# A change to a kernel

A Trainium2 kernel in Tile. Each change is traced through the code before it is run; then its result is given, and at the end why.

## The inputs

From the reference program:

~~~python
D_MODEL = 1024
BATCH = 1
SEQ = 512
DEPTH = 2
ATT_HEADS = 8
ATT_KV_GROUPS = 2
ATT_HPG = ATT_HEADS // ATT_KV_GROUPS
HEAD_DIM = 64
D_ATT = ATT_HEADS * HEAD_DIM
D_KV = ATT_KV_GROUPS * HEAD_DIM
N_BRANCH = 3
CMP_LEN = 32
CMP_STRIDE = 16
CMP_HIDDEN = 256
SLC_BLOCK = 64
SLC_TOPN = 16
WINDOW = 512
Q_BLOCK = 128
SEL_FORCE = 1.0e4
REL_BUCKETS = 32
REL_MAX_DIST = 128
GMLP_GROUPS = 4
GMLP_GROUP_DIM = 64
D_GMLP = GMLP_GROUPS * GMLP_GROUP_DIM
GMLP_CHUNK = 128
SSM_HEADS = 4
SSM_HEAD_DIM = 64
D_SSM = SSM_HEADS * SSM_HEAD_DIM
SSM_GROUPS = 2
SSM_STATE = 128
SSM_CONV = 4
SSM_CHUNK = 256
D_XBC = D_SSM + 2 * SSM_GROUPS * SSM_STATE
D_MIX = D_ATT + D_GMLP + D_SSM
D_ATT_IN = D_ATT + 6 * D_KV + ATT_HEADS * N_BRANCH
D_GMLP_IN = 2 * D_GMLP
D_SSM_IN = D_SSM + D_XBC + SSM_HEADS
D_IN = D_ATT_IN + D_GMLP_IN + D_SSM_IN
D_FF = 2816
N_SUB = 3
ALPHA = (2 * DEPTH) ** 0.25
BETA = (8 * DEPTH) ** -0.25
LN_EPS = 1e-5
_first_inputs = first_inputs
D_MIX_2 = D_MODEL
def setup_inputs(seed=0):
    out = dict(first_inputs(seed))
    for name, value in second_inputs(seed + 1).items():
        if name != "x":
            out[name + "_2"] = value
    return out
def setup_inputs(seed=0):
    import zlib
    import numpy as np
    out = dict(_drawn_inputs(seed))
    spreads = {}
    factors = {'dn_norm_g_2': 5.558, 'sc_norm_g_2': 3.063, 'norm2_g_2': 2.956, 'final_norm_g_2': 2.863}
    for name, (base, spread) in spreads.items():
        noise = np.random.default_rng([zlib.crc32(name.encode()), seed]).standard_normal(out[name].shape)
        drawn = base * np.exp(spread * noise) if base else spread * noise
        out[name] = __import__('jax').numpy.asarray(drawn.astype(out[name].dtype))
    for name, factor in factors.items():
        out[name] = (out[name] * factor).astype(out[name].dtype)
    return out
~~~

## The kernel

This version passes the check below. Parts that the changes do not touch are left out, as marked.

~~~python
import itertools
from contextlib import ExitStack
import numpy as np
import concourse.bass as bass
import concourse.tile as tile
from concourse import mybir
from concourse.masks import make_identity, make_upper_triangular
F32 = mybir.dt.float32
F32R = mybir.dt.float32r
BF16 = mybir.dt.bfloat16
AF = mybir.ActivationFunctionType
ALU = mybir.AluOpType
# ... lines 13 to 15 left out
D = 1024
KC = D // 128
T = 512
NT = T // 128
DFF = 2816
NF = DFF // 128
DEPTH = 2
# ... lines 23 to 28 left out
def bucket_onehot():
# ... lines 30 to 32 left out
    b = np.where(d < 16, d, np.minimum(large, 31))
# ... lines 34 to 37 left out
class Net:
    def __init__(self, ctx, tc, A):
        self.tc, self.nc, self.A = tc, tc.nc, A
# ... lines 41 to 43 left out
        self.rawp = pool("rawp", 2)
        self.wsp = pool("wsp", 3)
        self.small = pool("small", 4)
        self.pg = pool("pg", 3, space=PSUM)
        self.pa = pool("pa", 5, space=PSUM)
# ... lines 49 to 54 left out
        self.ident = self.const.tile([128, 128], F32, name="ident")
        make_identity(nc, self.ident)
# ... lines 57 to 66 left out
    def gbank(self, name="g"):
        return self.pg.tile([128, 512], F32, tag="g", name=name)
    def abank(self, name="a"):
        return self.pa.tile([128, 512], F32, tag="a", name=name)
    def split(self, hi, lo, src, eng=None):
        self.last_copy = self.nc.scalar.copy(hi, src)
        self.last_rest = (eng or self.nc.vector).tensor_tensor(lo, src, hi.bitcast(F32), op=ALU.subtract)
    def rsqrt(self, out, var, eps, scale=1.0):
# ... lines 75 to 77 left out
        self.nc.gpsimd.tensor_scalar(t[:p, :n], var, scale, eps, op0=ALU.mult, op1=ALU.add)
# ... lines 79 to 84 left out
    def load_columns(self, pool, part):
        nc, A = self.nc, self.A
# ... lines 87 to 96 left out
        for g, names in enumerate(groups):
# ... lines 98 to 109 left out
            nc.tensor.transpose(ps[:, :r], rows[:r, :], self.ident[:r, :r])
# ... lines 111 to 114 left out
    def ada_init(self, pool):
        nc, A = self.nc, self.A
        rows = pool.tile([KC, 128], F32, name="crow")
        nc.scalar.dma_start(rows, A["c"].rearrange("o (k p) -> (o k) p", p=128))
        ps = self.abank("cps")
        nc.tensor.transpose(ps[:, :KC], rows, self.ident[:KC, :KC])
# ... lines 121 to 125 left out
        tag, bufs = self.adabuf
        raw = pool.tile([128, D], F32, tag=tag, name="adaraw", bufs=bufs)
# ... lines 128 to 130 left out
    def ada_all(self, items, pool):
        at = [(*i, kc) for i in items for kc in range(KC)]
        ahead = self.ada_load(*at[0], pool)
        for n, (l, s, kind, kc) in enumerate(at):
            raw, last = ahead, kc == KC - 1
            if n + 1 < len(at) and not (last and kind == 2):
# ... lines 137 to 143 left out
            if last:
# ... lines 145 to 148 left out
    def ada_vector(self, l, s, kind, acc, pool):
        nc, A = self.nc, self.A
# ... lines 151 to 153 left out
        else:
            w = 1.0 if s == 1 else 0.5
            gw = self.rows.tile([128, D], F32, tag="gw", name="gw", bufs=2)
# ... lines 157 to 162 left out
            for h in range(2):
# ... lines 164 to 167 left out
                nc.vector.scalar_tensor_tensor(gw[:, sl], ps, w, brow[:, sl], op0=ALU.mult, op1=ALU.add)
            self.mod[l, s, 2] = gw
    def mod_column(self, l, s, kind, acc):
        nc = self.nc
        ps = self.abank("adaps")
# ... lines 173 to 181 left out
        hi = self.base.tile([128, KC, T], F32R, tag="b", name="hThi")
        lo = self.base.tile([128, KC, T], F32R, tag="b", name="hTlo")
        return hi, lo
    def to_hT(self, hT, src, pair, scale, bias, pool):
        nc = self.nc
        hi, lo = hT
        t0 = pair * 256
        for k2 in range(KC // 2):
            ps = self.abank("tps")
            for j in range(2):
                kc = 2 * k2 + j
                for t in range(2):
                    nc.tensor.transpose(ps[:, j * 256 + t * 128:j * 256 + (t + 1) * 128],
                                        src(pair * 2 + t, kc), self.ident)
            h_hi = hi[:, 2 * k2:2 * k2 + 2, t0:t0 + 256]
            h_lo = lo[:, 2 * k2:2 * k2 + 2, t0:t0 + 256]
            if bias is not None:
                h32 = pool.tile([128, 2, 256], F32, tag="t2", name="h32", bufs=self.nt2)
                for j in range(2):
                    kc = 2 * k2 + j
                    p = ps[:, j * 256:(j + 1) * 256]
                    nc.scalar.activation(h_hi[:, j, :], p, AF.Identity, scale=scale[:, kc:kc + 1], bias=bias[:, kc:kc + 1])
                    nc.vector.tensor_scalar(h32[:, j, :], p, scale[:, kc:kc + 1], bias[:, kc:kc + 1], op0=ALU.mult, op1=ALU.add)
                eng = nc.gpsimd if k2 % 2 else nc.vector
                eng.tensor_tensor(h_lo, h32, h_hi.bitcast(F32), op=ALU.subtract)
            else:
                for j in range(2):
                    kc = 2 * k2 + j
                    p = ps[:, j * 256:(j + 1) * 256]
                    nc.scalar.activation(h_hi[:, j, :], p, AF.Copy, scale=scale[:, kc:kc + 1])
                    nc.vector.scalar_tensor_tensor(h_lo[:, j, :], p, scale[:, kc:kc + 1], h_hi[:, j, :].bitcast(F32),
                                                   op0=ALU.mult, op1=ALU.subtract)
    def raw_cols(self, w, c0, n):
        raw = self.rawp.tile([128, KC, n], F32, tag="raw", name="raw")
        self.nc.sync.dma_start(raw, w[:, c0:c0 + n].rearrange("(k p) n -> p k n", p=128))
        return raw
    def split_w(self, src, place=None, eng=None):
        shp = list(src.shape)
        if place is None:
            hi = self.wsp.tile(shp, F32R, tag="hi", name="whi")
            lo = self.wsp.tile(shp, F32R, tag="lo", name="wlo")
        else:
            hi, lo = place
        self.split(hi, lo, src, eng)
        return hi, lo
    def places(self, pool, tags):
        def place(k):
            tag, bufs = tags[k]
            return pool.tile([128, 512], F32R, tag=tag, name="wx", bufs=bufs)
        return place
    def gemm_T(self, ps, w, hT, m=128, ts=slice(0, T)):
        for kc in range(KC):
            self.mm3(ps[:, ts], w[0][:, kc, :m], w[1][:, kc, :m], hT[0][:, kc, ts], hT[1][:, kc, ts], kc == 0, kc == KC - 1)
    def gemm_T_first(self, jobs, hT):
        for p in range(2):
            for ps, w in jobs:
                self.gemm_T(ps, w, hT, ts=slice(p * 256, p * 256 + 256))
    def gemm_rows(self, g32, nch, w, tick, pool, finish, place, order=None, gw=None, gtags=(), tail=4, geng=None):
        nc = self.nc
        banks = [[self.gbank("acc0") if t < 3 else self.abank("acc0"), self.abank("acc1")] for t in range(NT)]
        held = []
        order = order or list(range(nch // 2))
        for n2, c2 in enumerate(order):
            raw = self.rawp.tile([128, 2, D], F32, tag="raw", name="raw2")
            nc.sync.dma_start(raw, w[c2 * 256:(c2 + 1) * 256, :].rearrange("(c p) n -> p c n", p=128))
            for j in range(2):
                c, n = 2 * c2 + j, 2 * n2 + j
                if gw is not None:
                    nc.vector.tensor_tensor(raw[:, j, :], raw[:, j, :], gw(), op=ALU.mult)
                k = 4 * (n - (nch - tail))
                if k >= 0:
                    hh = [self.split_w(raw[:, j, h * 512:(h + 1) * 512], [place(k + 2 * h), place(k + 2 * h + 1)]) for h in range(2)]
                    ww = [h[0] for h in hh], [h[1] for h in hh]
                else:
                    ww = [[a[:, 0:512], a[:, 512:1024]] for a in self.split_w(raw[:, j, :])]
                tag, bufs = gtags[n - nch + 2] if gtags and n >= nch - 2 else ("t2", self.nt2)
                ghi, glo = [pool.tile([128, T], F32R, tag=tag, name="g" + k, bufs=bufs) for k in ("hi", "lo")]
                with self.tc.issue_after(self.last_copy.ins):
                    self.split(ghi, glo, g32(c), geng)
                held.append((n, ghi, glo, *ww))
                if n < nch - tail:
                    self._rows_mm(banks, held.pop(), range(NT), nch)
                tick()
        for t in range(NT):
            for h in held:
                self._rows_mm(banks, h, (t,), nch)
            finish(t, banks[t])
    def _rows_mm(self, banks, held, ts, nch):
        c, ghi, glo, whi, wlo = held
        for t in ts:
            a, b = ghi[:, t * 128:(t + 1) * 128], glo[:, t * 128:(t + 1) * 128]
            for h in range(2):
                self.mm3(banks[t][h], a, b, whi[h], wlo[h], c == 0, c == nch - 1)
    def half_sums(self, hT, pool):
        nc = self.nc
        quarter = lambda t, k, n: t[:, 4 * k:4 * k + 4, 256 * n:256 * n + 256]
        ta = self.base.tile([128, 4, 4, 256], F32R, tag="b", name="ta")
        t = {"t1": (ta[:, 0], ta[:, 1]), "t2": (ta[:, 2], ta[:, 3])}
        for nm in ("t3", "t4"):
            t[nm] = tuple(pool.tile([128, 4, 256], F32R, tag="T", name=nm, bufs=4) for _ in range(2))
        for z in range(2):
            sl = slice(2 * z, 2 * z + 2)
            def b(k, n, eng):
                o = pool.tile([128, 2, 256], F32, tag="g", name="bq", bufs=NF)
                eng.tensor_tensor(o, *[quarter(x, k, n)[:, sl].bitcast(F32) for x in hT], op=ALU.add)
                return o
# ... lines 288 to 300 left out
        A = {(j, k): raw[:, 4 * k:4 * k + 4, 128 * j:128 * j + 128] for j in range(2) for k in range(2)}
# ... lines 302 to 325 left out
    def seven_products(self, loads, rhs, pool):
# ... lines 327 to 333 left out
        gens, slots = {}, {}
        def prepare(s):
            if 2 * s >= 7 * n:
                return
            hi = self.wsp.tile([128, 2, 4, 128], F32R, tag="hi", name="whi")
            lo = self.wsp.tile([128, 2, 4, 128], F32R, tag="lo", name="wlo")
            for j in range(2):
# ... lines 341 to 343 left out
                if m == 0:
                    load(i + 1)
                    gens[i] = self.seven(raws.pop(i), pool)
                    next(gens[i])
# ... lines 348 to 353 left out
        for k in range(7 * n):
# ... lines 355 to 358 left out
            ps = (self.abank if k % 2 else self.gbank)("s")[:, L]
            w, h = slots.pop(k), rhs[m]
# ... lines 361 to 365 left out
            elif m == 1:
                add(u1[:, L], pu[:, L])
            elif m == 2:
                add(pu[:, R], pu[:, L])
            elif m == 3:
                add(u2[:, R], pu[:, R])
            elif m == 4:
                add(u2[:, L], u2[:, R])
            elif m == 5:
                add(u2[:, R], u2[:, R])
                add(pu[:, R], pu[:, R])
            elif m == 6:
# ... lines 378 to 381 left out
    def ffn(self, hT, w1, w3, w2, pool, tick, finish, late, gw=None, gtags=(("sq", 4),) * 2):
        nc = self.nc
        g32 = []
# ... lines 385 to 389 left out
        jobs = [(self.gbank("p"), half(r, j, nc.gpsimd)) for r, j in ((r1, 0), (r1, 1), (r3, 0))]
# ... lines 391 to 395 left out
        for j in range(2):
# ... lines 397 to 401 left out
            else:
                p = self.gbank("p")
                self.gemm_T(p, w, hT)
            next(steps)
            g = gtile()
            nc.vector.tensor_tensor(g, s, p, op=ALU.mult)
            g32.append(g)
            tick(0)
        next(steps)
        for i, u in enumerate(steps):
# ... lines 412 to 415 left out
            else:
                for k in range(2):
                    g = gtile()
                    nc.gpsimd.tensor_tensor(g, s[k], u[k], op=ALU.mult)
                    g32.append(g)
            tick(0)
        n = itertools.count()
        self.adabuf = ("T", 4)
        def rows_tick():
            tick(1)
            if next(n) in (2, 3, 10, 11, 12, 13, 14):
                next(late, None)
        self.gemm_rows(lambda c: g32[c], NF, w2, rows_tick, pool, finish, self.places(pool, [("g", NF)] * 16), gw=gw, gtags=gtags, geng=nc.gpsimd)
    def ln_rows(self, l, s, tile_of):
        gb = []
        for nm in ("ln_g", "ln_b"):
            for h in range(2):
                r = tile_of()
                self.nc.sync.dma_start(r, self.A[nm][l, s:s + 1, h * 512:(h + 1) * 512].partition_broadcast(128))
                gb.append(r)
# ... lines 436 to 471 left out
    def mod_cols(self, l, s, prev):
        nc = self.nc
        sh, sc = self.mod[l, s, 0], self.mod[l, s, 1]
        if prev is None:
# ... lines 476 to 489 left out
        nc, A = self.nc, self.A
# ... lines 491 to 511 left out
    def gelu2(self, out, x, pool, w):
# ... lines 513 to 517 left out
        nc.scalar.activation(t, t, AF.Tanh, scale=GC0 * GC1)
# ... lines 519 to 536 left out
    def conv(self, ps, taps, bias, pool, name):
# ... lines 538 to 543 left out
        if bias is None:
            nc.scalar.activation(y, ps, AF.Copy, scale=taps[-1])
        else:
            nc.scalar.activation(y, ps, AF.Identity, scale=taps[-1], bias=bias)
# ... lines 548 to 551 left out
    def mixer1_consts(self, l):
        nc, A = self.nc, self.A
# ... lines 554 to 560 left out
        c["ng"] = mp.tile([128, 2], F32, name="m1ng")
        nc.vector.tensor_scalar(c["ng"], self.col("ssm_norm_g", l * 2, 2), 0.5, None, op0=ALU.mult)
# ... lines 563 to 585 left out
        raw = self.rawp.tile([128, KC, 256], F32, tag="raw", name="raw")
# ... lines 587 to 589 left out
    def whalf(self, raw, j, eng=None):
        return self.split_w(raw[:, :, j * 128:(j + 1) * 128], None, eng)
    def ftile(self, raw, j, hT, bank, eng=None):
        ps = bank()
        self.gemm_T(ps, self.whalf(raw, j, eng), hT)
        return ps
    def mixer1(self, l, hT, mp):
        nc, A = self.nc, self.A
        c = self.m1
        W = A["w_in"][l]
        oT = mp.tile([128, 8, T], F32, name="oT")
        rc, rk = self.fpair(W, (512, 640)), self.fpair(W, (768, 1024))
        jobs = [(self.gbank("p"), self.whalf(r, j, nc.gpsimd)) for r, j in ((rc, 0), (rc, 1), (rk, 0))]
        self.gemm_T_first(jobs, hT)
        blks = self.blocks(c, [jobs[0][0], jobs[1][0]], oT)
# ... lines 605 to 607 left out
        self.key_stack(kst, kall, 1, self.ftile(rk, 1, hT, self.gbank))
# ... lines 609 to 617 left out
        next(comp)
        for f in range(2):
            self.queries(qs, f, self.ftile(rq, f, hT, self.gbank), mp)
            next(comp)
# ... lines 622 to 625 left out
        fill = self.fillers1(l, W, hT, c, dts, oT, qs, mp)
        back = iter(())
        n = 0
        for g in range(2):
            for i in range(NT):
                st = {}
                for b in range(2):
                    front = self.att_front(g, i, b, st, qs, M, kst, kcst, mp)
                    alive = [front, back]
                    while alive:
                        alive = [a for a in alive if next(a, alive) is not alive]
# ... lines 637 to 639 left out
                    for _ in range(1 + n % 2):
                        next(fill, None)
                    n += 1
                    back = self.att_back(g, i, b, st, vtok, gate, vbd, oT, mp)
        for _ in back:
            pass
        for _ in fill:
            pass
        return oT
    def fillers1(self, l, W, hT, c, dts, oT, qs, mp):
        raw = self.fpair(W, (256, 384))
        for f in (2, 3):
            self.queries(qs, f, self.ftile(raw, f - 2, hT, self.gbank), mp)
            yield
        gm = self.gmlp(l, W, hT, c, self.gmlp_weights(l, mp), oT, mp)
        for _ in range(3):
            next(gm)
            yield
        for f in range(2):
            xbc = []
            r1 = self.fpair(W, (2072 + f * 128, 2328 + f * 128))
            for k in range(3):
                if k == 2:
                    r1 = self.fpair(W, (2584 + f * 128, 1816 + f * 128))
                ps = self.ftile(r1, k % 2, hT, self.gbank, self.nc.gpsimd)
# ... lines 665 to 668 left out
                xbc.append(o)
                yield
            ps = self.ftile(r1, 1, hT, self.gbank, self.nc.gpsimd)
            t = mp.tile([128, 512], F32, tag="t2", name="zt", bufs=self.nt2)
            nc = self.nc
            nc.scalar.activation(t, ps, AF.Tanh, scale=0.5)
            nc.vector.scalar_tensor_tensor(oT[:, 6 + f, :], t, 1.0, ps, op0=ALU.add, op1=ALU.mult)
            yield
            yield from self.ssm(l, f, c, dts, xbc, oT, mp)
# ... lines 678 to 688 left out
    def queries(self, qs, f, ps, mp):
        nc = self.nc
        for hh in range(2):
            q = mp.tile([128, T], F32R, tag="q", name="q", bufs=5)
            r, o = slice(hh * 64, hh * 64 + 64), slice(64 - hh * 64, 128 - hh * 64)
            nc.scalar.activation(q[r, :], ps[r, :], AF.Copy, scale=-0.125)
            nc.vector.scalar_tensor_tensor(q[o, :], ps[r, :], -0.125, q[r, :].bitcast(F32), op0=ALU.mult, op1=ALU.subtract)
            qs[2 * f + hh] = q
    def values(self, W, hT, mp):
        nc = self.nc
        vtok = mp.tile([128, NT, 284], F32, name="vtok")
        banks = [self.gbank("va") if t < 2 else self.abank("va") for t in range(NT)]
        for k0, n in ((0, 3), (3, 3), (6, 2)):
            raw = self.rawp.tile([128, n, 284], F32, tag="raw", name="rawv")
# ... lines 703 to 705 left out
            for k in range(n):
                for t in range(NT):
                    ts = slice(t * 128, (t + 1) * 128)
                    self.mm3(banks[t][:, :284], hT[0][:, k0 + k, ts], hT[1][:, k0 + k, ts], whi[:, k, :], wlo[:, k, :],
                             k0 + k == 0, k0 + k == KC - 1)
        for t in range(NT):
            nc.vector.tensor_copy(vtok[:, t, :], banks[t][:, :284])
        gate = mp.tile([128, NT, 24], F32, name="gate")
        nc.scalar.activation(gate, vtok[:, :, 256:280], AF.Tanh, scale=0.5)
        nc.vector.tensor_scalar(gate, gate, 0.5, 0.5, op0=ALU.mult, op1=ALU.add)
        return vtok, gate
    def blocks(self, c, banks, oT):
        nc = self.nc
        blks = oT[:, 0:4, :].rearrange("p a b -> p (a b)").rearrange("p (j l g n) -> p j l g n", j=2, l=16, g=2)
        nc.gpsimd.memset(blks[:, :, :, :, 31:32], 0.0)
        for j in range(2):
            for g in range(2):
                for r in range(2):
                    src = banks[j][g * 64:g * 64 + 64, :]
# ... lines 725 to 729 left out
    def compress(self, l, c, blks, kcst, vbd, mp):
        nc, A = self.nc, self.A
        for j in range(2):
            hps = self.abank("hid")
            for half in range(2):
                w1 = self.rawp.tile([128, 8, 256], F32, tag="raw", name="cw1")
# ... lines 736 to 746 left out
            for m in range(2):
                nc.tensor.transpose(ps[:, m * 64:(m + 1) * 64], hid[:, m * 128:(m + 1) * 128], self.ident[:64, :64])
            if j == 0:
# ... lines 750 to 754 left out
                nc.scalar.activation(kcst[0], p, AF.Copy, scale=0.5)
# ... lines 756 to 768 left out
    def att_front(self, g, i, b, st, qs, M, kst, kcst, mp):
        nc = self.nc
        w, ts = 128 * (i + 1), slice(i * 128, (i + 1) * 128)
# ... lines 772 to 778 left out
        for q in range(4):
            h = 4 * g + q
            ps = self.abank("s")
            nc.tensor.matmul(ps[:, :w], qs[h][:, ts], hh[:, :w], start=True, stop=False)
            nc.tensor.matmul(ps[:, :w], qs[h][:, ts], ll[:, :w], start=False, stop=True)
# ... lines 784 to 786 left out
            nc.scalar.activation(p[:, :w], p[:, :w], AF.Exp, scale=-1.0, bias=nmin[:, 1 + b, q:q + 1],
                                 accum_out=den[:, 1 + b, q:q + 1])
            st[b].append(p)
            yield
        if b == 0:
            ps = self.abank("cs")
            for q in range(4):
                for k in range(2):
                    nc.tensor.matmul(ps[:, q * 32:(q + 1) * 32], qs[4 * g + q][:, ts], kcst[k][:, g * 32:(g + 1) * 32],
# ... lines 796 to 810 left out
    def att_back(self, g, i, b, st, vtok, gate, vbd, oT, mp):
# ... lines 812 to 828 left out
        def turned(j):
            pt = self.abank("pT")
            for q in range(4):
                nc.tensor.transpose(pt[:, q * 128:(q + 1) * 128], st[b][q][:, j * 128:(j + 1) * 128], self.ident)
# ... lines 833 to 835 left out
        if b == 0:
            pt = self.abank("pcT")
            nc.tensor.transpose(pt[:, :128], st["pc"].rearrange("p a b -> p (a b)"), self.ident)
# ... lines 839 to 853 left out
        if b == 1:
            nc.scalar.copy(oT[:, 2 * g:2 * g + 2, i * 128:(i + 1) * 128], og[:, :256].rearrange("p (a t) -> p a t", a=2))
    def gmlp_weights(self, l, mp):
# ... lines 857 to 859 left out
        ps = self.abank("wsps")
        for g in range(4):
            nc.tensor.transpose(ps[:, g * 128:(g + 1) * 128], ws[:, g, :], self.ident)
# ... lines 863 to 866 left out
    def gmlp(self, l, W, hT, c, wsT, oT, mp):
        nc, A = self.nc, self.A
# ... lines 869 to 872 left out
        banks = [self.gbank("gv") for t in range(2)]
        for k4 in range(2):
            raw = self.rawp.tile([128, 4, 256], F32, tag="raw", name="rawg")
            nc.sync.dma_start(raw, W[k4 * 512:(k4 + 1) * 512, 1560:1816].rearrange("(k p) n -> p k n", p=128))
            whi, wlo = self.split_w(raw)
            for k in range(4):
                kc = k4 * 4 + k
                for t in range(NT):
                    ts = slice(t * 128, (t + 1) * 128)
                    o = banks[t // 2][:, (t % 2) * 256:(t % 2) * 256 + 256]
                    mm = nc.tensor.matmul
                    mm(o, hT[0][:, kc, ts], whi[:, k, :], start=kc == 0 and t % 2 == 0, stop=False)
                    mm(o, hT[0][:, kc, ts], wlo[:, k, :], start=False, stop=False)
                    mm(o, hT[1][:, kc, ts], whi[:, k, :], start=False, stop=kc == KC - 1 and t % 2 == 1)
            yield
        for t2 in range(2):
            self.gelu2(v2[t2].rearrange("p a b -> p (a b)"), banks[t2], mp, 512)
# ... lines 890 to 903 left out
        raw = self.fpair(W, (1304, 1432))
        for f in range(2):
            ps = self.ftile(raw, f, hT, self.gbank, self.nc.gpsimd)
            self.gelu2(oT[:, 4 + f, :], ps, mp, 512)
            yield
        for f in range(2):
# ... lines 910 to 917 left out
            nc.vector.scalar_tensor_tensor(oT[:, 4 + f, :], s.rearrange("p a b -> p (a b)"), 0.5, oT[:, 4 + f, :], op0=ALU.mult, op1=ALU.mult)
# ... lines 919 to 923 left out
    def ssm_steps(self, c, vtok, mp):
# ... lines 925 to 933 left out
        ps = self.abank("aT")
        for t in range(NT):
            nc.tensor.transpose(ps[:4, t * 128:(t + 1) * 128], a[:, t, :], self.ident)
        aT = mp.tile([4, T], F32, tag="t2", name="aT", bufs=self.nt2)
        nc.vector.tensor_copy(aT, ps[:4, :])
        cs = mp.tile([4, 768], F32, name="cs")
        one = self.ones[:4, 0:1].to_broadcast([4, T])
        nc.vector.tensor_tensor_scan(cs[:, 0:512], one, aT, 0.0, op0=ALU.mult, op1=ALU.add)
        nc.vector.tensor_tensor_scan(cs[:, 512:768], one[:, :256], aT[:, 256:512], 0.0, op0=ALU.mult, op1=ALU.add)
        off = [0, 128, 512, 640]
        ps = self.abank("csT")
        for j in range(NT):
            nc.tensor.transpose(ps[:, j * 4:j * 4 + 4], cs[:, off[j]:off[j] + 128], self.ident[:4, :4])
        cc = mp.tile([128, NT, 4], F32, name="cc")
        nc.vector.tensor_scalar(cc, ps[:, :16].rearrange("p (a b) -> p a b", a=NT), -1.0, None, op0=ALU.mult)
        return dt, cs, cc
    def ssm(self, l, f, c, dts, xbc, oT, mp):
        nc = self.nc
        dt, cs, ncc = dts
        xs, B, C = xbc
        ps = self.abank("xT")
        for t in range(NT):
            nc.tensor.transpose(ps[:, t * 128:(t + 1) * 128], xs[:, t * 128:(t + 1) * 128], self.ident)
# ... lines 957 to 959 left out
        sc = []
        for j in range(NT):
# ... lines 962 to 968 left out
            sc.append(s)
        yield
        yps = self.abank("yT")
        for hh in range(2):
            h = 2 * f + hh
            sel = mp.tile([4, 128], F32, tag="sel", name="sel", bufs=2)
            nc.gpsimd.tensor_copy(sel, self.ident[:4, h:h + 1].to_broadcast([4, 128]))
            rb = [self.gbank("rb"), self.gbank("rb")]
            nc.tensor.matmul(rb[0], sel, cs[:, 0:512], start=True, stop=True)
            nc.tensor.matmul(rb[1][:, 0:256], sel, cs[:, 512:768], start=True, stop=True)
# ... lines 979 to 991 left out
        nc.gpsimd.tensor_tensor(g, g, oT[:, 6 + f, :], op=ALU.mult)
        r = self.row_bank(self.rms_cols(self.squares(g, mp), 0.25 / 128, LN_EPS), mp)
        nc.vector.scalar_tensor_tensor(oT[:, 6 + f, :], g, c["ng"][:, f:f + 1], r, op0=ALU.mult, op1=ALU.mult)
# ... lines 995 to 1001 left out
        ps = self.abank("ss")
# ... lines 1003 to 1007 left out
    def rms_cols(self, sq, scale, eps):
        r = self.small.tile([128, NT], F32, tag="rT", name="rT")
        self.rsqrt(r, self.sums_cols(sq), eps, scale)
        return r
    def row_bank(self, r, pool):
        nc = self.nc
        dg = pool.tile([128, NT, 128], F32, tag="t2", name="dg", bufs=self.nt2)
        nc.vector.tensor_tensor(dg, self.ident[:, None, :].to_broadcast([128, NT, 128]), r[:, :, None].to_broadcast([128, NT, 128]), op=ALU.mult)
        ps = self.abank("rowb")
# ... lines 1017 to 1023 left out
    def mixer2(self, l, hT, mp):
        nc, A = self.nc, self.A
        W = A["w_in_2"][l]
        oT = self.base.tile([128, 8, T], F32, tag="b", name="oT")
# ... lines 1028 to 1030 left out
        c["ng"] = mp.tile([128, 1], F32, name="ngc")
        nc.vector.tensor_scalar(c["ng"], self.col("dn_norm_g_2", l), 0.5, None, op0=ALU.mult)
# ... lines 1033 to 1041 left out
        first = [(self.gbank("p"), self.whalf(*next(fs), nc.gpsimd)) for _ in range(3)]
# ... lines 1043 to 1045 left out
        bank = lambda: ahead.pop(0) if ahead else self.ftile(*next(fs), hT, self.gbank)
        self.later = []
        fill = self.fillers2(l, W, hT, c, oT, mp)
        inv = iter(())
        for h in range(4):
            st = {}
            for k, _ in enumerate(self.delta_prep(h, st, c, oT, bank, mp)):
                next(inv, None)
                if h == 0 and k % 2 == 0:
                    next(fill)
            for _ in inv:
                pass
            inv = self.delta_solve(h, st, c, mp)
        for k, _ in enumerate(inv):
# ... lines 1060 to 1071 stand in the diff
        for f in range(4):
            cols += [2568 + f * 128, 3080 + f * 128, 2056 + f * 128]
        fs = self.stream(W, cols[:6])
        for f in range(2):
            yield from self.short_conv(l, f, fs, hT, oT, mp)
        yield from self.delta_gates(W, hT, c, mp)
        fs = self.stream(W, cols[6:])
        for f in range(2, 4):
            yield from self.short_conv(l, f, fs, hT, oT, mp)
    def delta_gates(self, W, hT, c, mp):
        nc = self.nc
        banks = [self.gbank("z") if t < 3 else self.abank("z") for t in range(NT)]
        for k4 in range(2):
            raw = self.rawp.tile([128, 4, 512], F32, tag="raw", name="rawz")
            nc.sync.dma_start(raw, W[k4 * 512:(k4 + 1) * 512, 1536:2048].rearrange("(k p) n -> p k n", p=128))
            for k2 in range(2):
                whi, wlo = self.split_w(raw[:, 2 * k2:2 * k2 + 2, :])
                for k in range(2):
                    kc = 4 * k4 + 2 * k2 + k
                    for t in range(NT):
                        ts = slice(t * 128, (t + 1) * 128)
                        self.mm3(banks[t], hT[0][:, kc, ts], hT[1][:, kc, ts], whi[:, k, :], wlo[:, k, :], kc == 0, kc == KC - 1)
# ... lines 1094 to 1096 left out
        for t in range(NT):
            th = mp.tile([128, T], F32, tag="t2", name="zt", bufs=self.nt2)
            nc.scalar.activation(th, banks[t], AF.Tanh, scale=0.5)
            z = mp.tile([128, T], F32, tag=("e", "kT")[t % 2], name="z", bufs=2)
            nc.vector.scalar_tensor_tensor(z, th, 1.0, banks[t], op0=ALU.add, op1=ALU.mult)
            c["z"].append(z)
        yield
    def decays(self, W, hT, c, mp):
        nc = self.nc
        raw = self.small.tile([128, KC, 8], F32, tag="rawba", name="rawba", bufs=1)
# ... lines 1107 to 1109 left out
        ps = self.abank("ba")
# ... lines 1111 to 1115 left out
        ps = self.abank("baps")
        for i in range(NT):
            nc.tensor.transpose(ps[:, i * 16:i * 16 + 16], baT[:, i * 128:(i + 1) * 128], self.ident[:16, :16])
# ... lines 1119 to 1127 left out
        nc.scalar.activation(beta, ba[:, :, 0:4], AF.Tanh, scale=0.5)
# ... lines 1129 to 1132 left out
        ps = self.abank("gcs")
# ... lines 1134 to 1137 left out
        for i in range(NT):
            nc.tensor.transpose(pr[:4, i * 128:(i + 1) * 128], G[:, i, :], self.ident)
# ... lines 1140 to 1142 left out
        nc.vector.tensor_copy(c["sel"], self.ident[:4, 0:4, None].to_broadcast([4, 4, 128]))
        nc.vector.tensor_tensor(flat(ed), flat(G), ps[:, 16:32], op=ALU.add)
        nc.scalar.activation(c["eG"], G, AF.Exp)
        nc.scalar.activation(ed, ed, AF.Exp, scale=-1.0)
        nc.scalar.activation(flat(c["egl"]), ps[:, 16:32], AF.Exp, scale=-1.0)
    def delta_prep(self, h, st, c, oT, bank, mp):
# ... lines 1149 to 1152 left out
        v4 = lambda ps: ps.rearrange("p (i c) -> p i c", i=NT)
        col = lambda nm: self.small.tile([128, NT], F32, tag=nm, name=nm, bufs=2)
        taps = lambda f: [c["cw"][:, t * 12 + f:t * 12 + f + 1] for t in range(4)]
        cs = [slice(i * 128, (i + 1) * 128) for i in range(NT)]
# ... lines 1157 to 1165 left out
        for i in range(NT):
            nc.scalar.activation(e[:, i, :], rg[:, cs[i]], AF.Relu, scale=-1.0, bias=G[:, i, h:h + 1])
        nc.scalar.activation(e, e, AF.Exp, scale=-1.0)
        eg = t2("eg")
        nc.scalar.activation(eg, rg, AF.Exp)
        ps = self.abank("ktok")
        for i in range(NT):
            nc.tensor.transpose(ps[:, cs[i]], kT[:, cs[i]], self.ident)
        yield
        ss, junk = col("kss"), t2("junk")
        for i in range(NT):
            nc.scalar.activation(junk[:, cs[i]], ps[:, cs[i]], AF.Square, accum_out=ss[:, i:i + 1])
# ... lines 1178 to 1183 left out
        nc.vector.tensor_tensor(kbg, v4(ps), bc4(cb), op=ALU.mult)
        nc.vector.tensor_tensor(c["kdec"][:, :, h, :], v4(ps), bc4(cd), op=ALU.mult)
# ... lines 1186 to 1189 left out
        qT = oT[:, h, :]
# ... lines 1191 to 1193 left out
        for i in range(NT):
            nc.tensor.matmul(kk[:, cs[i]], kT[:, cs[i]], kT[:, cs[i]], start=True, stop=True)
        at = t2("at", [128, NT, 128])
        nc.vector.tensor_tensor(at, v4(kk), e, op=ALU.mult)
        yield
        ps = self.abank("atT")
        for i in range(NT):
            nc.tensor.transpose(ps[:, cs[i]], at[:, i, :], self.ident)
        Al = st["Al"] = mp.tile([128, 2, NT, 64], F32, tag="Al", name="Al", bufs=2)
        for r, z, k in ((0, 0, 0), (1, 0, 1), (1, 1, 0)):
            r = slice(64 * r, 64 * r + 64)
            nc.vector.tensor_tensor(Al[r, z], v4(ps)[r, :, 64 * k:64 * k + 64], brk[r, :, None].to_broadcast([64, NT, 64]), op=ALU.mult)
        qk = self.abank("qk")
        for i in range(NT):
            nc.tensor.matmul(qk[:, cs[i]], kT[:, cs[i]], qT[:, cs[i]], start=True, stop=True)
        nc.vector.tensor_tensor(c["PT"][:, :, h, :], v4(qk), e, op=ALU.mult)
# ... lines 1210 to 1217 left out
        ps = self.abank("vtok")
        for i in range(NT):
            nc.tensor.transpose(ps[:, cs[i]], vT[:, cs[i]], self.ident)
        bv = st["bv"] = own("bv")
        nc.vector.tensor_tensor(bv, v4(ps), bc4(beta[:, :, h]), op=ALU.mult)
        yield
    def delta_solve(self, h, st, c, mp):
        nc = self.nc
        v4 = lambda ps: ps.rearrange("p (i c) -> p i c", i=NT)
        h4 = lambda ps: ps[:, :NT * 64].rearrange("p (i c) -> p i c", i=NT)
        own = lambda nm: mp.tile([128, NT, 64], F32, tag=nm, name=nm, bufs=2)
        cs = [slice(i * 128, (i + 1) * 128) for i in range(NT)]
        top, low = slice(0, 64), slice(64, 128)
        Al = st["Al"]
# ... lines 1232 to 1240 left out
        def turned(bank, x):
            for i in range(NT):
                nc.tensor.transpose(bank[top, cs[i]], x[:, i, :], self.ident)
            return bank[top].rearrange("p (i h c) -> p h i c", i=NT, h=2)
        mm = nc.tensor.matmul
        for lev in range(6):
            Ao = own("Ao")
            nc.gpsimd.tensor_tensor(Ao, Al[:, 0], self.lev[:, lev, None, :].to_broadcast([128, NT, 64]), op=ALU.mult)
# ... lines 1249 to 1268 left out
            else:
                for r, f in diag:
                    nc.vector.tensor_tensor(f, BT[r], t[r], op=ALU.subtract)
                for i in range(NT):
                    nc.tensor.transpose(q[top, i * 64:i * 64 + 64], full[top, i, 0:64], self.ident[top, top])
# ... lines 1274 to 1276 left out
        for i in range(NT):
            mm(p2[top, i * 64:i * 64 + 64], Al[low, 1, i, :], full[low, i, 64:128], start=True, stop=True)
# ... lines 1279 to 1285 left out
        yield
        BT = full
        ps = self.abank("wT")
        for i in range(1, NT):
            nc.tensor.matmul(ps[:, cs[i]], st["kbg"][:, i, :], BT[:, i, :], start=True, stop=True)
        nc.scalar.copy(c["wT"][:, 1:, h, :], v4(ps)[:, 1:])
        ps = self.abank("u0")
        for i in range(NT):
            nc.tensor.matmul(ps[:, cs[i]], BT[:, i, :], st["bv"][:, i, :], start=True, stop=True)
        nc.scalar.copy(c["u0"][:, :, h, :], v4(ps))
        yield
    def delta_scan(self, c, oT, mp):
# ... lines 1298 to 1304 stand in the diff
                vps = self.abank("vn")
                for h in range(4):
                    nc.tensor.matmul(hb(vps, h), c["wT"][:, i, h, :], S[:, h, :], start=True, stop=True)
                vn = mp.tile([128, 4, 128], F32, tag="vn", name="vn", bufs=1)
                nc.vector.tensor_tensor(vn, v4(vps), c["u0"][:, i], op=ALU.add)
            else:
                vn = c["u0"][:, 0]
            if i < NT - 1:
                sps = self.abank("S")
                for h in range(4):
                    nc.tensor.matmul(hb(sps, h), c["kdec"][:, i, h, :], vn[:, h, :], start=True, stop=True)
                Sn = mp.tile([128, 4, 128], F32, tag="S", name="S", bufs=2)
                if i:
                    nc.gpsimd.tensor_tensor(Sn, S, c["egl"][:, i, :, None].to_broadcast([128, 4, 128]), op=ALU.mult)
                    nc.vector.tensor_tensor(Sn, Sn, v4(sps), op=ALU.add)
                else:
                    nc.vector.tensor_copy(Sn, v4(sps))
            ops = self.abank("o")
            if i:
                for h in range(4):
                    nc.tensor.matmul(hb(ops, h), oT[:, h, cs], S[:, h, :], start=h == 0, stop=False)
            for h in range(4):
                nc.tensor.matmul(hb(ops, h), c["PT"][:, i, h, :], vn[:, h, :], start=not i and h == 0, stop=h == 3)
# ... lines 1328 to 1339 stand in the diff
        junk = mp.tile([128, 4, 128], F32, tag="t2", name="junk", bufs=self.nt2)
        for h in range(4):
            nc.scalar.activation(junk[:, h, :], o[:, h, :], AF.Square, accum_out=ss[:, h:h + 1])
        nc.vector.tensor_scalar(fq, c["rq"][:, i, :], 128.0 ** -0.5, None, op0=ALU.mult)
        nc.vector.tensor_tensor(ss, ss, fq, op=ALU.mult)
        nc.vector.tensor_tensor(ss, ss, fq, op=ALU.mult)
        self.rsqrt(rr, ss, EPS, 1.0 / 128)
        nc.vector.tensor_tensor(rr, rr, fq, op=ALU.mult)
        z = c["z"][i].rearrange("p (h d) -> p h d", h=4)
        nc.vector.tensor_tensor(z, z, rr[:, :, None].to_broadcast([128, 4, 128]), op=ALU.mult)
        nc.vector.tensor_tensor(z, z, o, op=ALU.mult)
        return z
    def short_conv(self, l, f, fs, hT, oT, mp):
        nc = self.nc
        t2 = lambda nm, shape=[128, 512]: mp.tile(shape, F32, tag="sc", name=nm, bufs=4)
        def product():
            ps = self.ftile(*next(fs), hT, self.gbank)
            if self.later:
                self.later.pop(0)()
# ... lines 1359 to 1367 left out
        nc.scalar.activation(y, xp[:, 0:T], AF.Copy, scale=tap[0])
# ... lines 1369 to 1376 left out
        def rows():
            nc.vector.scalar_tensor_tensor(oT[:, 4 + f, :], y, self.col("sc_norm_g_2", l * 4 + f), self.row_bank(st["r"], mp), op0=ALU.mult, op1=ALU.mult)
        self.later += [cols, rows]
        yield
    def load_levels(self, lev, pool):
# ... lines 1382 to 1384 left out
        self.nc.vector.tensor_tensor(self.id2, self.ident[:, 0:64], self.ident[:, 64:128], op=ALU.add)
    def spill(self, t):
        self.nc.sync.dma_start(self.xdram[t * 128:(t + 1) * 128, :], self.x[:, t, :])
    def reload(self, src=None):
        self.alloc_x()
        src = self.xdram if src is None else src
# ... lines 1391 to 1408 left out
        nc, A = self.nc, self.A
# ... lines 1410 to 1414 left out
        raw = [pool.tile([128, D], F32, name=f"aw{k}") for k in range(2 * KC)]
# ... lines 1416 to 1435 left out
    def finisher(self, src, cols, pool, post):
        st = {}
        def finish(t, bank):
# ... lines 1439 to 1447 left out
        return finish
    def gains(self, ls, pool, src=None):
        self.reload(src)
        if ls is None:
# ... lines 1452 to 1459 left out
    def block1(self, onehot):
        nc, A = self.nc, self.A
# ... lines 1462 to 1465 left out
        for l in range(DEPTH):
            for s in (0, 2):
                with self.phase(f"ffn{l}{s}", 6) as pool:
# ... lines 1469 to 1483 left out
                    steps.append(self.ada_all(items, pool))
# ... lines 1485 to 1489 left out
                    def tick(rows):
                        due[0] += 2 if rows else max(before, 12) / 22
                        while due[0] >= 1:
                            next(it, None)
                            due[0] -= 1
                    last = l + 1 == DEPTH and s == 2
                    new = {}
                    def post(t, bank):
                        if not last:
# ... lines 1499 to 1506 left out
                    if last:
                        fin = self.finisher(lambda t, kc: half(new[t], kc), lambda: (self.col("norm1_g_2", 0, KC), None), pool, post)
                    else:
                        fin = self.finisher(xrow, lambda: self.mod_cols(*((l, 1) if s == 0 else (l + 1, 0)), (l, s)), pool, post)
                    def finish(t, bank):
                        for _ in it:
                            pass
                        fin(t, bank)
                    self.ffn(self.hT, A["ffn_w1"][l, s // 2], A["ffn_w3"][l, s // 2], A["ffn_w2"][l, s // 2], pool,
                             tick, finish, late, gw=lambda: self.mod[l, s, 2],
                             gtags=[("T" if last else "sq", 4)] * 2)
                if s == 0:
                    with self.phase(f"mix{l}", 6) as pool:
                        oT = self.mixer1(l, self.hT, pool)
# ... lines 1521 to 1529 left out
                        fin = self.finisher(xrow, lambda: self.mod_cols(l, 2, (l, 1)), pool, post)
                        where = [("p", 8)] * 8 + [("pT", 2)] * 2 + [("xbc", 3)] * 3 + [("gv", 2)] * 2 + [("sc0", 1)]
                        self.gemm_rows(lambda k: oT[:, k, :], 8, A["w_out"][l], lambda: None, pool, fin, self.places(pool, where), order=[3, 0, 2, 1],
                                       gw=lambda: self.mod[l, 1, 2], gtags=[("q", 5), ("q", 5)])
# ... lines 1534 to 1536 left out
    def network(self, out, onehot, lev):
        nc, A = self.nc, self.A
        half = self.half
        with ExitStack() as ctx:
            self.rows = ctx.enter_context(self.tc.tile_pool(name="rows", bufs=2))
            self.mc = ctx.enter_context(self.tc.tile_pool(name="mc", bufs=1))
            self.block1(onehot)
        for l in range(DEPTH):
            with self.phase(f"mixb{l}", 8) as pool:
                self.load_levels(lev, pool)
                oT = self.mixer2(l, self.hT, pool)
                self.reload()
                new = {}
                def post(t, bank):
                    self.add_rows(t, bank)
                    self.spill(t)
# ... lines 1553 to 1559 stand in the diff
                if last:
                    fg = pool.tile([128, D], F32, name="fg")
                    nc.sync.dma_start(fg, A["final_norm_g_2"][None, :].partition_broadcast(128))
                new = {}
                def post(t, bank):
                    self.add_rows(t, bank)
                    if last:
                        r = self.small.tile([128, 1], F32, tag="rr1", name="rr1")
                        xt = self.x[:, t, :]
                        self.rms_stat(xt, self.junk(pool, "pu"), r)
                        for h in range(2):
                            sl = slice(h * 512, (h + 1) * 512)
                            nc.vector.scalar_tensor_tensor(xt[:, sl], xt[:, sl], r, fg[:, sl], op0=ALU.mult, op1=ALU.mult)
# ... lines 1573 to 1576 left out
                fin = post
                if not last:
                    fin = self.finisher(lambda t, kc: half(new[t], kc), lambda: (self.col("norm1_g_2", (l + 1) * KC, KC), None), pool, post)
                self.ffn(self.hT, A["ffn_w_gate_2"][l], A["ffn_w_up_2"][l], A["ffn_w_down_2"][l], pool, lambda rows: None, fin, self.gains(None, pool))
_INS = ['x', 'c', 'rel_bias', 'ada_w', 'ada_b', 'ln_g', 'ln_b', 'ffn_w1', 'ffn_w3', 'ffn_w2', 'w_in', 'w_out', 'cmp_pe',
        'cmp_w1', 'cmp_b1', 'cmp_w2', 'gmlp_ln_g', 'gmlp_ln_b', 'gmlp_ws', 'gmlp_bs', 'ssm_conv_w', 'ssm_conv_b',
        'ssm_dt_bias', 'ssm_a_log', 'ssm_d', 'ssm_norm_g', 'norm1_g_2', 'w_in_2', 'dn_conv_w_2', 'dn_a_log_2',
        'dn_dt_bias_2', 'dn_norm_g_2', 'sc_conv_w_2', 'sc_norm_g_2', 'w_out_2', 'norm2_g_2', 'ffn_w_gate_2',
# ... lines 1585 to 1589 left out
    arrays, A = {}, {}
# ... lines 1591 to 1595 left out
        A[name] = give(name, inputs[name])
# ... lines 1597 to 1603 left out
~~~

## The check

Each version is built for the chip and then run in the instruction-level simulator with its race detector on. The run must end, and the outputs must be finite and agree with the reference within bounds. A version can fail by a data race, a semaphore race, a deadlock, NaN or inf, wrong values, a read of memory that it has not written, or a refusal by the build. The simulator fills memory that was never written with NaN and refuses most reads of bytes that still belong to an earlier tile. Tile gives a tile its slot at its first write; tiles of one tag take their slots in the order in which the code first writes them, while other ready work may be reordered; a deadlock over slots is found when the kernel is built.

## Change 1, to the kernel above

~~~diff
--- before.py
+++ after.py
@@ -1060,12 +1060,9 @@
             if k % 2 == 0:
                 next(fill)
         for _ in self.delta_scan(c, oT, mp):
-            if next(fill, self) is self and self.later:
-                self.later.pop(0)()
+            next(fill, None)
         for _ in fill:
             pass
-        for k in self.later:
-            k()
         return oT
     def fillers2(self, l, W, hT, c, oT, mp):
         cols = []
@@ -1298,7 +1295,7 @@
         nc = self.nc
         hb = lambda t, h: t[:, h * 128:(h + 1) * 128]
         v4 = lambda ps: ps.rearrange("p (h c) -> p h c", h=4)
-        S = None
+        S = last = None
         for i in range(NT):
             cs = slice(i * 128, (i + 1) * 128)
             if i:
@@ -1328,12 +1325,15 @@
             o2 = self.delta_norm(i, v4(ops), c, mp)
             if i < NT - 1:
                 S = Sn
+            if last is not None:
+                last()
+            def last(o2=o2, cs=cs):
+                ps = self.abank("oT")
+                for h in range(4):
+                    nc.tensor.transpose(hb(ps, h), o2[:, h, :], self.ident)
+                nc.scalar.activation(oT[:, 0:4, cs], v4(ps), AF.Copy, scale=c["ng"])
             yield
-            ps = self.abank("oT")
-            for h in range(4):
-                nc.tensor.transpose(hb(ps, h), o2[:, h, :], self.ident)
-            nc.scalar.activation(oT[:, 0:4, cs], v4(ps), AF.Copy, scale=c["ng"])
-            yield
+        self.later.insert(0, last)
     def delta_norm(self, i, o, c, mp):
         nc = self.nc
         ss, fq, rr = [self.small.tile([128, 4], F32, tag=nm, name=nm, bufs=2) for nm in ("ss2", "fq", "rr")]
@@ -1553,7 +1553,7 @@
                     new[t] = self.row_rms(t, self.row_tiles(pool, ("kbg", "bv")))
                 fin = self.finisher(lambda t, kc: half(new[t], kc), lambda: (self.col("norm2_g_2", l * KC, KC), None), pool, post)
                 where = [(t, 2) for t in ("B", "BT", "P", "Ao", "S", "kT") for _ in range(2)] + [("sc", 4)] * 4
-                self.gemm_rows(lambda k: oT[:, k, :], 8, A["w_out_2"][l], lambda: None, pool, fin, self.places(pool, where), order=[2, 0, 1, 3],
+                self.gemm_rows(lambda k: oT[:, k, :], 8, A["w_out_2"][l], lambda: self.later and self.later.pop(0)(), pool, fin, self.places(pool, where), order=[2, 0, 1, 3],
                                gtags=[("e", 2), ("Al", 2)])
             with self.phase(f"ffnb{l}", 11) as pool:
                 last = l + 1 == DEPTH
~~~

### Trace

1. The diff in order.
 - `mixer2`, scan loop: `if next(fill, self) is self and self.later: self.later.pop(0)()` becomes `next(fill, None)`. The drain `for k in self.later: k()` goes. Touches the list `self.later`.
 - `delta_scan` head: `S = last = None`.
 - `delta_scan` body: the transposes of `o2` into `abank("oT")` (PSUM tag "a") and the copy into `oT[:, 0:4, cs]` become a closure `last(o2=o2, cs=cs)`, run one trip later; one yield per trip instead of two. The final closure goes to `self.later.insert(0, last)`.
 - `network`: the tick of `gemm_rows` changes from `lambda: None` to `self.later and self.later.pop(0)()`. Touches PSUM tags "a" and "g", the columns of `oT`, and SBUF tags "kT", "sc", "t2".

2. The closure in the scan. At i=0, `last` is None, so nothing runs; then `last` is bound to o2 of chunk 0 and cs 0:128. At i=1, `last()` writes `oT[:, 0:4, 0:128]`; i=2 writes 128:256; i=3 writes 256:384. After the loop the closure for 384:512 is inserted. Does a late write to `oT[:, 0:4, cs]` spoil the q data that the scan reads? `nc.tensor.matmul(hb(ops, h), oT[:, h, cs], ...)` reads only its own chunk, and that chunk is written a trip later. The default arguments bind o2 and cs at definition. This closes.

3. Lifetime of o2. `delta_norm` returns `z = c["z"][i]`, and these tiles alternate over tags ("e", "kT") with `bufs=2`, so four are live. z[3] sits in "kT". Does `gemm_rows` reuse "kT" before `last` reads it? With tail 4, `place(k)` begins at n=4. At n=4 k is 0..3 (B, B, BT, BT), and at n=6 k is 8..11 (S, S, kT, kT). The first pop comes at n=0, so z[3] is read before "kT" is rewritten. "sc" is taken at n=7 with k=12..15. By code order these SBUF tags close.

4. What `self.later` holds on entering `gemm_rows`. Each `short_conv` ends with `self.later += [cols, rows]`, and the printed pop in `product()` happens only when a product is made. There are three columns per f in `cols`, so f=1 finds two entries and pops them, and f=2 and f=3 do likewise. The pair of f=3 is added after its last product, so no product can pop it. Formerly the scan loop or the drain ran them; both are gone. `last` is inserted too: the `for` over `delta_scan` runs it to its end. If `fill` ends by then, the list is [last, cols3, rows3]. If f=3 is still to make products, some of those may take `last`, but cols3 and rows3 remain in either case.

5. Data order of the pops against `order=[2, 0, 1, 3]`. The chunks c are 4, 5, 0, 1, 2, 3, 6, 7. With three entries, tick n=0 (after c=4) runs `last`, tick n=1 (after c=5) runs cols3, and tick n=2 (after c=0) runs rows3. c=0 reads `oT[:, 0, :]` after `last` was emitted, and c=7 reads `oT[:, 7, :]` after rows3. Every read is emitted after its write, so stale values are not what this order produces.

6. PSUM slots at those ticks. `self.pg = pool("pg", 3, space=PSUM)` and `self.pa = pool("pa", 5, space=PSUM)`: 8 banks in all, the 8 of 2 KiB per partition that the Trainium skill's PSUM page gives. `banks = [[self.gbank("acc0") if t < 3 else self.abank("acc0"), self.abank("acc1")] ...]` takes, for t=0..3, three "g" and 1+4 = 5 "a". A slot is taken at the first write. At n=0, `if n < nch - tail:` is 0 < 4, so `_rows_mm(banks, held.pop(), range(NT), nch)` writes all eight banks, and only then does `tick()` run. All five "a" slots therefore belong to accumulators when the first deferred closure is emitted.

7. Can the closure get an "a" slot? `last` writes `ps = self.abank("oT")`, a sixth tile of a tag with five slots, first written after the five. It needs some accumulator to be released. A release follows that accumulator's last access: its matmuls for every c up to n=7, then `finish(t, banks[t])`.

8. Do those matmuls depend on the closure? At n=2, c=0, `self.split(ghi, glo, g32(c), geng)` reads all of `oT[:, 0, :]`, which includes columns 384:512. Their final values are written only by `nc.scalar.activation(oT[:, 0:4, cs], v4(ps), AF.Copy, scale=c["ng"])` inside `last`. The matmuls of c=0 read that ghi and glo and go into the banks of every t. Chain: the "oT" bank waits for release of an accumulator; each accumulator waits for c=0; c=0 waits for `last`; `last` waits for the "oT" bank. This is a cycle. Might bank t=0 escape because it uses only columns 0:128? Each instruction of the split covers all 512 columns, and both banks of every t take its output.

9. Could reordering break it? The n=1 work (c=5) may pass the stalled transposes, but c=0 cannot, for its data comes from them. Moving "oT" ahead of the accumulators is excluded, since one tag's tiles are first written in code order.

10. Is the ffn's use of ticks with `abank("adaps")` the same case? There the modulation built during the rows feeds later stages; the accumulating matmuls take `g32` and the current `gw`. A stalled "adaps" can wait for a finished row bank without holding that bank back, so it forms no such cycle.

11. If `last` had been popped earlier by a product, rows3 would repeat the cycle. `row_bank` takes `abank("rowb")` and its result writes `oT[:, 7, :]`, which c=7 must read before any accumulator is finished.

12. Weighing. SBUF lifetimes and emission order hold. The slot cycle on PSUM tag "a" does not depend on schedule or on the unprinted lines, and it arises with either content of `self.later`. It is met while slots are assigned at build, before any value is computed. The forecast is a deadlock over the five "a" banks in the mixer-2 output projection.

Verdict before the run: it deadlocks (chance of passing: 3 in 100).

### Result

The version deadlocked.

~~~text
DeadlockException: Deadlock detected!
Tile ss_25367 (needed by I-25368, InstMatmult from kernel.py::1004) is waiting for a slot of tag 'a' of pool 'pa' (bufs=5); all of that tag's slots are held by acc0_25330, acc1_25325, acc1_25327, acc1_25329, acc1_25331.
Tile raw_25760 (needed by I-25761, InstDMACopy from kernel.py::216) is waiting for a slot of tag 'raw' (without tag= or offset=, a tile's tag is its name) of pool 'rawp' (bufs=2); all of that tag's slots are held by raw2_25506, raw_25758.
Tile wx_25524 (needed by I-25526, InstTensorCopy from kernel.py::72) is waiting for a slot of tag 'sc' of pool 'mixb0' (bufs=4); all of that tag's slots are held by scy_25277, sq_25317, wx_25520, wx_25521.
Tile whi_25768 (needed by I-25770, InstTensorCopy from kernel.py::72) is waiting for a slot of tag 'hi' of pool 'wsp' (bufs=3); all of that tag's slots are held by whi_25416, whi_25448, whi_25763.
If the tiles on a line above must be live at the same time, raise bufs= for their tag or give some of them another tag.
  line 1599, in kernel: with tile.TileContext(nc) as tc:
~~~

## Trying a fix

Step 11's branch happened: the first tile refused on tag 'a' is ss_25367 from line 1004, not "oT", so a product had likely popped `last` already. The other entry popped at n=0 is f=3's `cols`. By then `_rows_mm` has written all eight banks, and the five slots of 'pa' are one acc0 and four acc1. They are released after c=7, which reads `oT[:, 7, :]`, written by `rows` from what `cols` computes. The 'sc' line follows: scy_25277 and sq_25317 likely await those closures. The new tick of the `w_out_2` projection set it off. A repair must emit every deferred closure before the first accumulator write; the projection's first load keeps them inside `gemm_rows`. The other printed ticks defer no input of their own matmuls.

~~~diff
--- before.py
+++ after.py
@@ -237,5 +237,5 @@
             for ps, w in jobs:
                 self.gemm_T(ps, w, hT, ts=slice(p * 256, p * 256 + 256))
-    def gemm_rows(self, g32, nch, w, tick, pool, finish, place, order=None, gw=None, gtags=(), tail=4, geng=None):
+    def gemm_rows(self, g32, nch, w, tick, pool, finish, place, order=None, gw=None, gtags=(), tail=4, geng=None, first=lambda: None):
         nc = self.nc
         banks = [[self.gbank("acc0") if t < 3 else self.abank("acc0"), self.abank("acc1")] for t in range(NT)]
@@ -245,4 +245,6 @@
             raw = self.rawp.tile([128, 2, D], F32, tag="raw", name="raw2")
             nc.sync.dma_start(raw, w[c2 * 256:(c2 + 1) * 256, :].rearrange("(c p) n -> p c n", p=128))
+            if not n2:
+                first()
             for j in range(2):
                 c, n = 2 * c2 + j, 2 * n2 + j
@@ -1554,5 +1556,5 @@
                 fin = self.finisher(lambda t, kc: half(new[t], kc), lambda: (self.col("norm2_g_2", l * KC, KC), None), pool, post)
                 where = [(t, 2) for t in ("B", "BT", "P", "Ao", "S", "kT") for _ in range(2)] + [("sc", 4)] * 4
-                self.gemm_rows(lambda k: oT[:, k, :], 8, A["w_out_2"][l], lambda: self.later and self.later.pop(0)(), pool, fin, self.places(pool, where), order=[2, 0, 1, 3],
+                self.gemm_rows(lambda k: oT[:, k, :], 8, A["w_out_2"][l], lambda: None, pool, fin, self.places(pool, where), order=[2, 0, 1, 3], first=lambda: [k() for k in self.later],
                                gtags=[("e", 2), ("Al", 2)])
             with self.phase(f"ffnb{l}", 11) as pool:
~~~

The closures now claim "ss", "rowb" and, if left, "oT" before any accumulator takes a bank; their readers need no accumulator, so those slots come free. They also precede the "t2" tiles ghi and glo, so `row_bank`'s dg cannot wait on the projection, and "sc" drains before k=12. Remaining risk: the closures follow `self.reload()`, as the ticks already did, and left-out lines could hide a lifetime fault. That risk looks small. Chance of passing: 88 in 100.

The patched version passed the check.

The run confirms that the patch cures the deadlock; the patched version was not run on a chip. It gives up spreading the closures over the ticks. "must emit every deferred closure before the first accumulator write" is too strong: one "a" slot kept free until they have run would do. "is f=3's `cols`" and "defer no input of their own matmuls" guess at left-out lines.

## Why change 1 failed

Postponed work that produces an operand of an accumulation must get its PSUM slot before accumulators that need that operand hold all of that tag. The rule comes from the message and from the five buffers of `pa`. Before the change, the scan loop's pops and the drain `for k in self.later: k()` in `mixer2` emitted all remaining postponed work ahead of the accumulators.

On a chip. The build stops while the instructions are being ordered, so no program exists and nothing reaches a chip.

The trace in hindsight. Step 6 decided it: five "a" accumulators are written before a closure that they depend on. Steps 7 and 8 name the wrong closure: their cycle through `last`, its "oT" bank and c=0 likely did not arise. Step 5's case of three entries, where "tick n=0 (after c=4) runs `last`", likely did not arise, because `last` was likely popped earlier by a product of f=3, as step 4 allowed; step 3 likely puts the read of z[3] too late, at n=0, though its lifetime conclusion stands. Step 9's "c=0 cannot" likely falls as well, since `last`, already popped, was not stalled. Step 11 found the right branch and c=7, but its "rows3 would repeat the cycle" looks one closure too late: "ss" stalls before "rowb". Step 10 guesses about left-out modulation lines. The verdict held. The patched version passed with the closures run ahead of the accumulators, which fits step 6.

To carry over. When postponed work moves into a loop whose accumulators already hold every slot of a PSUM tag, check whether that work needs a slot of the same tag and whether the accumulators need its result before they are released.
